# A change to a kernel

A Trainium2 kernel in Tile for eight cores. Each change is traced through the code before it is run; then its result is given, and at the end why.

## The inputs

From the reference program:

~~~python
D_MODEL = 1024
BATCH = 1
SEQ = 512
DEPTH = 1
EPS = 1e-6
GLA_HEADS = 4
GLA_DK = 64
GLA_DV = 128
GLA_GATE_RANK = 16
GLA_TAU = 16.0
GLA_CHUNK = 64
DSA_HEADS = 8
DSA_Q_RANK = 256
DSA_KV_RANK = 128
DSA_HEAD_DIM = 64
DSA_V_DIM = 64
IDX_HEADS = 8
IDX_DIM = 32
DSA_TOPK_MAX = 256
Q_BLOCK = 128
MLSTM_HEADS = 4
MLSTM_DQK = 64
MLSTM_DV = 128
MLSTM_CONV = 4
MLSTM_CHUNK = 64
N_EXPERTS = 64
TOP_K = 6
N_GROUPS = 8
TOPK_GROUPS = 4
EXPERT_FF = 256
SHARED_FF = 256
ROUTED_SCALE = 2.5
TOKEN_BLOCK = 128
GLA_QK = GLA_HEADS * GLA_DK
GLA_V = GLA_HEADS * GLA_DV
DSA_V = DSA_HEADS * DSA_V_DIM
MLSTM_QK = MLSTM_HEADS * MLSTM_DQK
MLSTM_V = MLSTM_HEADS * MLSTM_DV
IN_SIZES = (GLA_QK, GLA_QK, GLA_V, GLA_V, GLA_GATE_RANK,
            DSA_Q_RANK, DSA_KV_RANK, IDX_DIM, IDX_HEADS,
            MLSTM_QK, MLSTM_QK, MLSTM_V, MLSTM_HEADS, MLSTM_HEADS, MLSTM_V,
            3 * D_MODEL)
N_IN = sum(IN_SIZES)
kernel_name = 'hybrid_gla_dsa_mlstm_moe'
~~~

The reference program's inputs, by name, type and shape, before any split over the cores:

~~~text
x: bfloat16 [1, 512, 1024]
c: bfloat16 [1, 1024]
ada_w: bfloat16 [1, 1024, 6144]
ada_b: bfloat16 [1, 6144]
norm_mix: bfloat16 [1, 1024]
norm_ffn: bfloat16 [1, 1024]
w_in: bfloat16 [1, 1024, 6592]
gla_w_a2: bfloat16 [1, 16, 256]
gla_b_a: bfloat16 [1, 256]
gla_norm: bfloat16 [1, 512]
dsa_norm_q: bfloat16 [1, 256]
dsa_norm_kv: bfloat16 [1, 128]
dsa_w_uq: bfloat16 [1, 256, 8, 64]
dsa_w_uk: bfloat16 [1, 128, 8, 64]
dsa_w_uv: bfloat16 [1, 128, 8, 64]
dsa_w_qi: bfloat16 [1, 256, 8, 32]
mlstm_conv: bfloat16 [1, 4, 512]
mlstm_b_i: bfloat16 [1, 4]
mlstm_b_f: bfloat16 [1, 4]
mlstm_norm: bfloat16 [1, 512]
w_up_a: bfloat16 [1, 512, 1024]
w_up_b: bfloat16 [1, 512, 1024]
w_up_c: bfloat16 [1, 512, 1024]
w_o: bfloat16 [1, 1024, 1024]
router_w: bfloat16 [1, 1024, 64]
router_bias: bfloat16 [1, 64]
exp_w_gate: bfloat16 [1, 64, 1024, 256]
exp_w_up: bfloat16 [1, 64, 1024, 256]
exp_w_down: bfloat16 [1, 64, 256, 1024]
sh_w_gate: bfloat16 [1, 1024, 256]
sh_w_up: bfloat16 [1, 1024, 256]
sh_w_down: bfloat16 [1, 256, 1024]
norm_final: bfloat16 [1024]
~~~

## The kernel

This version passes the check below. Parts that the changes do not touch are left out, as marked.

~~~python
import ml_dtypes
import numpy as np
import concourse.bass as bass
import concourse.tile as tile
from concourse import mybir
F32 = mybir.dt.float32
BF = mybir.dt.bfloat16
F16 = mybir.dt.float16
I32 = mybir.dt.int32
ALU = mybir.AluOpType
ACT = mybir.ActivationFunctionType
AX = mybir.AxisListType
GROUPS = [list(range(8))]
NEG = -1.0e30
EPS = 1e-6
_DBG = None
def input_shard_spec():
    all8 = ("core_a", "core_b", "hbm")
# ... lines 19 to 27 stand in the diff
    cols = {}
    cols["ident"] = np.eye(128)
    cols["fold"] = (p[:, None] % 64 == p[None, :] % 64).astype(float)
    cols["off10"] = ((p[:, None] < 64) & (p[None, :] == p[:, None] + 64)).astype(float)
    lm = np.zeros((128, 7, 64))
    s = np.arange(64)[:, None]
    t = np.arange(64)[None, :]
    lm[:64, 0] = s == t
    for l in range(1, 7):
        b = 1 << l
        lm[:64, l] = (s // b == t // b) & (s % b < b // 2) & (t % b >= b // 2)
    cols["lmask"] = lm.reshape(128, 448)
    b4 = np.zeros((128, 4))
    b4[:4] = np.eye(4)
    cols["b4"] = b4
    cols["jm"] = (p[:, None] // 64 == np.arange(2)[None, :]).astype(float)
    hs = np.zeros((128, 2, 128))
# ... lines 45 to 47 left out
    cols["hsel"] = hs.reshape(128, 256)
    ca = np.zeros((128, 64))
    ca[:64] = np.where(s <= t, 0.0, NEG)
    cols["caus"] = ca
    sl = np.zeros((128, 4, 2, 64))
# ... lines 53 to 58 left out
    for k, v in cols.items():
        off[k] = (n, v.shape[1])
        n += v.shape[1]
        parts.append(v)
    return np.concatenate(parts, axis=1).astype(np.float32), off, sl[:2].reshape(2, 512)
def _core_table():
    p = np.arange(128)
    rows = []
    poss = []
    off = {}
    for r in range(8):
        cols = {}
        j = np.arange(256)[None, :]
        tt = (p % 64)[:, None]
        sidx = (p // 64)[:, None] * 256 + j
        cols["cmask"] = np.where(sidx <= 64 * r + tt, 0.0, NEG)
        rel = np.arange(512) - 64 * r
        poss.append(np.stack([rel // 16, rel % 16]))
        R = np.arange(8)
        tri = ((R[None, :] > R[:, None]) & (R[None, :] < r)).astype(float)
        cols["tri"] = np.broadcast_to(tri.reshape(1, 64), (128, 64))
# ... lines 80 to 86 stand in the diff
            off[k] = (n, v.shape[1])
            n += v.shape[1]
            parts.append(v)
        rows.append(np.concatenate(parts, axis=1))
    return np.stack(rows).astype(np.float32), off, np.stack(poss)
def kernel(tc, ins, outs):
    nc = tc.nc
    V, S, G, T = nc.vector, nc.scalar, nc.gpsimd, nc.tensor
    Q = nc.sync
    out = outs[0]
    ctab_np, coff, slope_np = _const_table()
    ptab_np, poff, pos_np = _core_table()
    ctab_d = nc.inline_tensor(ctab_np, name="ctab")
    ptab_d = nc.inline_tensor(ptab_np, name="ptab")
    fh_np = np.zeros((128, 2, 128))
    pp_ = np.arange(128)
    for s_ in range(2):
        fh_np[:, s_] = (pp_[:, None] // 64 == s_) & (pp_[:, None] % 64 == pp_[None, :] % 64)
    fh_d = nc.inline_tensor(fh_np.reshape(128, 256).astype(ml_dtypes.bfloat16), name="fhd")
# ... lines 106 to 111 stand in the diff
    from contextlib import ExitStack
    outer = ExitStack()
    with outer:
        P = outer.enter_context(tc.tile_pool(name="persist", bufs=1))
        PS = outer.enter_context(tc.tile_pool(name="psum", bufs=2, space=bass.MemoryType.PSUM))
        PJ = outer.enter_context(tc.tile_pool(name="psumj", bufs=2, space=bass.MemoryType.PSUM))
        PD = outer.enter_context(tc.tile_pool(name="psumd", bufs=4, space=bass.MemoryType.PSUM))
        def ps(dt=F32):
            n = 512 if dt == F32 else 1024
            return PS.tile([128, n], dt, tag="ps", name="ps")
        def pj2(dt=F32):
            return PJ.tile([128, 512], dt, tag="pj", name="pj")
        def pq4(dt=F32):
            n = 512 if dt == F32 else 1024
            return PD.tile([128, n], dt, tag="pd", name="pd")
        def dbg(name, ap):
            if _DBG is not None:
# ... lines 129 to 134 stand in the diff
            return SC.tile(shape, dt, tag="s2k", name=name)
        def allgather(*pairs):
            with tc.collective(replica_groups=GROUPS, shared_outs=[d for d, _ in pairs], sems=1) as c:
                (recv,) = c.sems
                inc = 0
                for d, s_ in pairs:
                    inc += c.remote_dma_broadcast_einops(d, s_, remote_sem=recv, repeat="R p f -> S p R f")
                c.wait_inc(recv, inc, acquire=[d for d, _ in pairs])
        def alltoall(dst, src_, pat):
            with tc.collective(replica_groups=GROUPS, shared_outs=[dst], sems=1) as c:
                (recv,) = c.sems
                inc = c.remote_dma_broadcast_einops(dst, src_, remote_sem=recv, rearrange=pat)
                c.wait_inc(recv, inc, acquire=[dst])
        ms = ExitStack()
        ET = mybir.EngineType
        ms.enter_context(tc.manual_schedule(engines={ET.PE, ET.Activation, ET.DVE, ET.SP, ET.Pool}))
        rows1 = M_.tile([22, 128], BF, name="rows1")
        identb = P.tile([128, 128], BF, name="identb")
        xn = M_.tile([67, 1024], BF, name="xn")
        xb = W("x")[0].rearrange("(b r) d -> b r d", b=8)
        Q.dma_start(identb[:], idb_d[:])
        S.dma_start(rows1[0:8, :], W("c")[0].rearrange("(a b) -> a b", b=128))
        S.dma_start(rows1[8:14, :], W("ada_b")[0].rearrange("(a b) -> a b", b=128))
        S.dma_start(rows1[14:22, :], W("norm_mix")[0].rearrange("(a b) -> a b", b=128))
        Q.dma_start(xn[0:64, :], xb[bass.ds(pid, 1), :, :].rearrange("o r d -> (o r) d"))
        adaw = []
        def adachunk(i):
            t_ = WS.tile([128, 8, 520], BF, tag="w", name="adaw")
            Q.dma_start(t_[:, :, 0:384], W("ada_w")[0].rearrange("(k p) n -> p k n", p=128)[:, :, i * 384:i * 384 + 384])
            adaw.append(t_)
        adachunk(0)
        adachunk(1)
        Q.dma_start(xn[64:67, :], xb[bass.ds((pid + 7) % 8, 1), 61:64, :].rearrange("o r d -> (o r) d"))
        win = W("w_in")[0].rearrange("(k p) n -> p k n", p=128)
        def wchunk(c0, c1, after=None):
            t_ = WS.tile([128, 8, 520], BF, tag="w", name="wch")
            if after is not None:
                S.copy(t_[0:1, 0, 0:1], after)
            Q.dma_start(t_[:, :, 0:c1 - c0], win[:, :, c0:c1])
            return t_
# ... lines 175 to 180 left out
        for k, c in rsrc:
            a = W(k)
# ... lines 183 to 192 left out
        G.dma_start(bif[:, 0:1], W("mlstm_b_i").rearrange("o h -> h o"))
        G.dma_start(bif[:, 1:2], W("mlstm_b_f").rearrange("o h -> h o"))
        G.dma_start(wa2[:], W("gla_w_a2")[0])
        G.dma_start(convw[:], W("mlstm_conv")[0].rearrange("k (a b) -> (k a) b", b=128))
        ctab = P.tile([128, ctab_np.shape[1]], F32, name="ctab")
        ptab = P.tile([128, ptab_np.shape[2]], F32, name="ptab")
# ... lines 199 to 205 left out
            o, w = coff[k]
            return ctab[:, o:o + w]
        def pc_(k):
            o, w = poff[k]
            return ptab[:, o:o + w]
        ident = cc_("ident")
        onest = P.tile([128, 128], F32, name="onest")
        G.memset(onest[:], 1.0)
        ones = onest[:]
        z = M_.tile([128, 3, 64], F32, name="z")
        G.memset(z[:, 2, :], 0.0)
        STM = M_.tile([128, 260], F32, name="STM")
# ... lines 218 to 224 stand in the diff
            with nc.named_scope("fl." + key):
                for _ in range(FILL.get(key, 0)):
                    T.matmul(t_[:, c0:c0 + 128], identb[:], identb[:], start=True, stop=True)
        def rsqrt(pool, name, src_, w, parts=128, scale=None, eps=EPS):
            va = pool.tile([parts, w], F32, name=name + "_var")
            r = pool.tile([parts, w], F32, name=name + "_r")
            t_ = pool.tile([parts, w], F32, name=name + "_t")
            if scale is None:
                V.tensor_scalar(va[:], src_, eps, None, op0=ALU.add)
            else:
                V.tensor_scalar(va[:], src_, scale, eps, op0=ALU.mult, op1=ALU.add)
            V.tensor_single_scalar(r[:].bitcast(I32), va[:].bitcast(I32), 1, op=ALU.logical_shift_right)
            V.tensor_scalar(r[:].bitcast(I32), r[:].bitcast(I32), -1.0, float(0x5F3759DF), op0=ALU.mult, op1=ALU.add)
            for _ in range(2):
                V.tensor_tensor(t_[:], r[:], r[:], op=ALU.mult)
                V.scalar_tensor_tensor(t_[:], t_[:], -0.5, va[:], op0=ALU.mult, op1=ALU.mult)
                V.scalar_tensor_tensor(r[:], t_[:], 1.5, r[:], op0=ALU.add, op1=ALU.mult)
# ... lines 242 to 244 left out
        pvt = ps(BF)
        T.transpose(pvt[:, 0:22], rows1[:], identb[0:22, 0:22])
        vec1 = P.tile([128, 22], F32, name="vec1")
        V.tensor_copy(vec1[:], pvt[:, 0:22])
        cst = M_.tile([128, 8], F32, name="cst")
        S.activation(cst[:], vec1[:, 0:8], ACT.Tanh, scale=0.5)
        S.activation(sqx[:], xn[:], ACT.Square, accum_out=ssq[:])
# ... lines 252 to 255 left out
        pmod = ps()
        fl("mod0", pmod, 128)
        for m in range(6):
            if m == 3:
                fl("mod1", pmod, 128)
# ... lines 261 to 264 left out
        V.tensor_reduce(mod_own[:], pmod[:, 0:12].rearrange("p (m two) -> p m two", two=2), axis=AX.X, op=ALU.add)
        V.scalar_tensor_tensor(mod_own[:], mod_own[:], 0.5, vec1[:, 8:14], op0=ALU.mult, op1=ALU.add)
        V.tensor_copy(wqi[0:1, 0, 0:1], mod_own[0:1, 0:1])
        Q.dma_start(wqi[:], W("dsa_w_qi")[0].rearrange("(k p) h d -> p k (h d)", p=128))
        Q.dma_start(wsm[:, :, 0:16], win[:, :, 1536:1552])
        Q.dma_start(wsm[:, :, 16:24], win[:, :, 3000:3008])
        Q.dma_start(ctab[:], ctab_d[:])
        mod = P.tile([128, 8, 6], F32, name="mod")
# ... lines 273 to 277 left out
        V.tensor_scalar(dg[:, 0, :], identb[0:67, 0:67], r1[:], None, op0=ALU.mult)
        V.scalar_tensor_tensor(dg[:, 1, :], identb[0:67, 0:67], r1[:], dg[:, 0, :], op0=ALU.mult, op1=ALU.subtract)
        pxr = [pq4(), pq4()]
        def pxs(k):
            return pxr[k // 4][:, (k % 4) * 67:(k % 4) * 67 + 67]
        fl("xT", pxr[1])
# ... lines 284 to 287 left out
        V.tensor_copy(kdup[:], w0[:, :, 384:416].unsqueeze(2).to_broadcast([128, 8, 4, 32]))
        wqd = M_.tile([128, 2, 8, 4, 32], BF, name="wqd", tag="a4")
        A1 = P.tile([128, 8], F32, name="A1")
# ... lines 291 to 294 left out
        for k in range(4):
            V.tensor_scalar(h[:, k, :], pxs(k), A1[:, k:k + 1], sh1[:, k:k + 1], op0=ALU.mult, op1=ALU.add)
            S.activation(h[:, k + 4, :], pxs(k + 4), ACT.Identity, scale=A1[:, k + 4:k + 5], bias=sh1[:, k + 4:k + 5])
        for hf in range(2):
            sl_ = slice(4 * hf, 4 * hf + 4)
            S.copy(HL[:, sl_, 0, :], h[:, sl_, 0:64])
# ... lines 301 to 303 left out
        pvt2 = ps(BF)
        T.transpose(pvt2[:, 0:NR], rows[0:NR, :], identb[0:NR, 0:NR])
        vec = P.tile([128, 64], F32, name="vec")
        S.copy(vec[:, 0:NR], pvt2[:, 0:NR])
        for k in range(2):
            V.tensor_copy(wqd[:, k], wqi[:, k, :].rearrange("p (h d) -> p h d", d=32).unsqueeze(2).to_broadcast([128, 8, 4, 32]))
# ... lines 310 to 316 left out
        def projA(wt, offs):
            pp = pj2()
# ... lines 319 to 321 left out
        def projF(wt):
            pp = pj2()
# ... lines 324 to 327 left out
        def projN(dst, wt):
            pp = pj2()
# ... lines 330 to 332 left out
            S.copy(dst, pp[0:64, :])
            S.copy(lo_[:], pp[64:128, :])
# ... lines 335 to 337 left out
        pk = pq4()
        fl("kk", pk, 128)
        accT(pk[:, 0:64], lambda k: kdup[:, k, :, :].rearrange("p a b -> p (a b)"))
        KKb = M_.tile([128, 64], BF, name="KKb")
        S.copy(KKb[:], pk[:, 0:64])
        for o in (32, 96):
            V.tensor_tensor(KKb[o:o + 32, :], pk[o:o + 32, 0:64], KKb[o:o + 32, :], op=ALU.subtract)
        KX = M_.tile([128, 8, 64], BF, name="KX")
        allgather((KX[:], KKb[:]))
        pj = pq4()
        for i in range(2):
            accT(pj[:, i * 64:i * 64 + 64], lambda k, i=i: w0[:, k, i * 128:i * 128 + 128])
        c3h = M_.tile([128, 3, 64], BF, name="c3h")
        c3l = M_.tile([128, 3, 64], BF, name="c3l")
        for i in range(2):
            S.activation(c3h[:, i, :], pj[:, i * 64:i * 64 + 64], ACT.Copy, scale=vec[:, i:i + 1])
            V.scalar_tensor_tensor(c3l[:, i, :], pj[:, i * 64:i * 64 + 64], vec[:, i:i + 1], c3h[:, i, :], op0=ALU.mult, op1=ALU.subtract)
        pw = ps()
        accT(pw[:, 64:128], lambda k: w0[:, k, 256:384])
        pqi = pq4()
        fl("qi", pqi)
# ... lines 359 to 367 left out
        S.copy(Qb[:], pqi[:])
# ... lines 369 to 371 left out
        for j in range(2):
            S.copy(wix[64 * j:64 * j + 64, :], pwv[0:64, :, j])
        w5 = wchunk(2488, 3000, Qb[0:1, 0:1])
        Q.dma_start(ptab[:], ptab_d[:][bass.ds(pid, 1), :, :].rearrange("o p n -> (o p) n"))
        ww = [wchunk(0, 512)]
        ckr = M_.tile([128, 64], F32, name="ckr")
        S.copy(ckr[:], pw[:, 64:128])
        S.copy(HH[:, :, 0, :], h[:, :, 64:67])
        V.tensor_tensor(HH[:, :, 1, :], h[:, :, 64:67], HH[:, :, 0, :], op=ALU.subtract)
        sq3 = M_.tile([128, 3, 64], F32, name="sq3")
        S.activation(sq3[:, 0:2, :], v4(pj[:, 0:128]), ACT.Square, scale=1.0 / 16)
        S.activation(sq3[:, 2, :], ckr[:], ACT.Square, scale=128.0 ** -0.5)
# ... lines 384 to 423 left out
        cum = M_.tile([128, 3, 64], F32, name="cum")
# ... lines 425 to 482 left out
        def g_topk():
# ... lines 484 to 502 left out
            eq = scr([128, 256], F32, "eq")
# ... lines 504 to 559 left out
        def g_att():
# ... lines 561 to 581 left out
            for g in range(4):
                pl = pls[g]
                V.tensor_reduce(sx[:, g, 0:1], pl[:], axis=AX.X, op=ALU.max, negate=True)
                pb = M_.tile([128, 512], F16, name="pb", bufs=4)
# ... lines 586 to 595 left out
            for st in range(4):
                pt_ = pts[st // 2]
                of = (st % 2) * 512
# ... lines 599 to 630 left out
        def g_proj():
            cw = M_.tile([128, 4, 4], F32, name="cw")
            pcw = PJ.tile([128, 1024], BF, tag="pj", name="pcw")
# ... lines 634 to 693 left out
            for c in range(6):
# ... lines 695 to 698 left out
                else:
                    nm = ("w_up_c", "w_up_a", "w_up_b")[c - 3]
                    t_ = WS.tile([128, 4, 1024], BF, tag="w", name=nm)
# ... lines 702 to 716 left out
        def g_ml():
            pa = ps()
# ... lines 719 to 750 left out
        def g_gla():
# ... lines 752 to 754 left out
            pt = ps()
# ... lines 756 to 764 left out
        def g_glai():
            for l in range(1, 7):
                b = 1 << l
                nb = 128 // b
# ... lines 769 to 789 left out
            for i in range(2):
                for j in range(2):
# ... lines 792 to 796 left out
                    sm = scr([64, 7, 64], F32, "sm")
# ... lines 798 to 805 left out
        def g_cml():
            STMA = o["STMA"]
            tri = pc_("tri").rearrange("p (a b) -> p a b", b=8)
            mt = M_.tile([4, 8, 8], F32, name="mt")
# ... lines 810 to 834 left out
            S.copy(wM[:], pwm[:, 0:16].rearrange("p (a b) -> p a b", b=8))
# ... lines 836 to 838 left out
            V.tensor_reduce(nst[:], nt[:], axis=AX.X, op=ALU.add)
            pd_ = M_.tile([128, 7, 2, 128], F32, name="pd1", tag="pd")
            G.tensor_tensor(pd_[:], STMA[:, 0:7, 0:256].rearrange("p r (i n) -> p r i n", i=2),
                            wM[:].rearrange("p i r -> p r i")[:, 0:7, :].unsqueeze(3).to_broadcast([128, 7, 2, 128]), op=ALU.mult)
            yield
            V.tensor_reduce(SS[:, 1, :, :].rearrange("p i n -> p (i n)"), pd_[:].rearrange("p r i n -> p (i n) r"), axis=AX.X, op=ALU.add)
            yield
        def g_cgl():
            STGA = o["STGA"]
            SS = o["SS"]
            tri = pc_("tri").rearrange("p (a b) -> p a b", b=8)
            tg = M_.tile([128, 2, 8, 8], F32, name="tg")
            for i in range(2):
                V.tensor_tensor(tg[:, i], tri, STGA[:, :, 256 + i].unsqueeze(1).to_broadcast([128, 8, 8]), op=ALU.mult)
                V.tensor_reduce(wG[:, i, :], tg[:, i], axis=AX.X, op=ALU.add)
            S.activation(wG[:], wG[:], ACT.Exp)
            yield
            V.tensor_tensor(wG[:], wG[:], pc_("ind").unsqueeze(1).to_broadcast([128, 2, 8]), op=ALU.mult)
            pd_ = M_.tile([128, 7, 2, 128], F32, name="pd0", tag="pd")
            G.tensor_tensor(pd_[:], STGA[:, 0:7, 0:256].rearrange("p r (i n) -> p r i n", i=2),
                            wG[:].rearrange("p i r -> p r i")[:, 0:7, :].unsqueeze(3).to_broadcast([128, 7, 2, 128]), op=ALU.mult)
            yield
            V.tensor_reduce(SS[:, 0, :, :].rearrange("p i n -> p (i n)"), pd_[:].rearrange("p r i n -> p (i n) r"), axis=AX.X, op=ALU.add)
            yield
        def head_out(key, name, pnum, gg, add_den):
            sqn = M_.tile([128, 256], F32, name=name + "_sq")
            S.activation(sqn[:], pnum[:, 0:256], ACT.Square, scale=128.0 ** -0.5)
            yield
            pst = ps()
            fl(key + "st", pst, 128)
# ... lines 869 to 871 left out
            if add_den is None:
# ... lines 873 to 881 left out
            pR = ps()
            fl(key + "R", pR)
# ... lines 884 to 889 left out
            S.copy(hl_[:, :, 0, :], v4(tt_[:]))
# ... lines 891 to 893 left out
        def g_mout():
            rexp, qcm, kcT, aw = o["rexp"], o["qcm"], o["kcT"], o["aw"]
            pb1 = ps()
            fl("O1", pb1)
# ... lines 898 to 901 left out
            V.tensor_tensor(Wm[:], aw[:, 0, :].unsqueeze(2).to_broadcast([64, 4, 64]),
                            pb1[0:64, 0:256].rearrange("p (h t) -> p h t", t=64), op=ALU.subtract)
            V.scalar_tensor_tensor(Wm[:], Wm[:], 0.0, cc_("caus")[0:64, :].unsqueeze(1).to_broadcast([64, 4, 64]),
# ... lines 905 to 907 left out
            psc = ps()
            fl("O2", psc)
# ... lines 910 to 922 left out
            pnum = pq4()
            fl("O3", pnum)
# ... lines 925 to 927 left out
            pden = ps()
# ... lines 929 to 938 left out
        def g_gout():
            po = pq4()
            fl("o1", po)
# ... lines 942 to 948 left out
        def g_up():
            for bi, (nm, key, gsec) in enumerate((("w_up_c", "ochl", 2), ("w_up_a", "oahl", 0))):
                wt = o[nm]
                hl_ = o[key]
                for hf in range(2):
                    pu = pj2()
                    fl("U%d" % (1 + 2 * bi + hf), pu)
                    sl_ = slice(4 * hf, 4 * hf + 4)
                    for i in range(4):
                        m = hf * 4 + i
                        for k in range(4):
                            for hl in range(2):
                                T.matmul(pu[:, i * 64:i * 64 + 64], wt[:, k, m * 128:m * 128 + 128], hl_[:, k, hl, :],
                                         start=(k == 0 and hl == 0), stop=(k == 3 and hl == 1))
                    dst = mix[:, sl_, :] if bi == 0 else scr([128, 4, 64], F32, "mxt")[:]
                    V.scalar_tensor_tensor(dst, o["gat"][:, 8 * gsec + 4 * hf:8 * gsec + 4 * hf + 4, :], 1.0, v4(pu[:, 0:256]),
# ... lines 965 to 968 left out
        xT = P.tile([128, 8, 64], F32, name="xT")
        g1h = P.tile([128, 8], F32, name="g1h")
        A2 = P.tile([128, 8], F32, name="A2")
        def g_misc():
            pxt = ps()
            for k in range(8):
                T.matmul(pxt[:, k * 64:k * 64 + 64], xn[0:64, k * 128:k * 128 + 128], identb[0:64, 0:64], start=True, stop=True)
            S.copy(xT[:], v4(pxt[:]))
# ... lines 977 to 980 left out
        gens = dict(T=g_topk(), Z=g_log(), K=g_kv(), L=g_lat(), A=g_att(), P=g_proj(), M=g_ml(), G=g_gla(), I=g_glai(),
                    m=g_cml(), g=g_cgl(), O=g_mout(), o=g_gout(), U=g_up(), X=g_misc())
        def emit(seq):
            for ch in seq.split():
                nrep = 1
                if ch[0].isdigit():
                    nrep, ch = int(ch[:-1]), ch[-1]
                for _ in range(nrep):
                    next(gens[ch])
        emit("K Z T T Z T T T P T T L Z T T P Z T M I T T P M I L G T P M L T M T A G T A T G T P m A A A P A I P A m I A g m g A O I P g O A I P I O O O o o O P o P o O o P U U U U X")
        wos = []
        for hf in range(2):
# ... lines 993 to 1014 stand in the diff
            pu = pq4()
            fl("ub%d" % hf, pu)
            sl_ = slice(4 * hf, 4 * hf + 4)
            for i in range(4):
                m = hf * 4 + i
                for k in range(4):
                    for hl in range(2):
                        T.matmul(pu[:, i * 64:i * 64 + 64], wt[:, k, m * 128:m * 128 + 128], obhl[:, k, hl, :],
                                 start=(k == 0 and hl == 0), stop=(k == 3 and hl == 1))
            yb = scr([128, 4, 64], F32, "yb")
            V.scalar_tensor_tensor(yb[:], gat[:, 8 + 4 * hf:12 + 4 * hf, :], 1.0, v4(pu[:, 0:256]), op0=ALU.add, op1=ALU.mult)
            V.tensor_tensor(mix[:, sl_, :], mix[:, sl_, :], yb[:], op=ALU.add)
            S.copy(mixhl[:, sl_, 0, :], mix[:, sl_, :])
            V.tensor_tensor(mixhl[:, sl_, 1, :], mix[:, sl_, :], mixhl[:, sl_, 0, :], op=ALU.subtract)
        x2 = P.tile([128, 8, 64], F32, name="x2")
        sq2 = scr([128, 8, 64], F32, "sq2")
        xa = scr([128, 8, 64], F32, "xa")
        pr2 = ps()
        pus = []
        for hf in range(2):
            pu = pq4()
            fl("wo%d" % hf, pu)
            pus.append(pu)
            for i in range(4):
                for k in range(8):
                    for hl in range(2):
                        T.matmul(pu[:, i * 64:i * 64 + 64], wos[hf][:, k, i * 128:i * 128 + 128], mixhl[:, k, hl, :],
                                 start=(k == 0 and hl == 0), stop=(k == 7 and hl == 1))
        for hf in range(2):
            sl_ = slice(4 * hf, 4 * hf + 4)
            pu = pus[hf]
            for m in range(4 * hf, 4 * hf + 4):
                V.scalar_tensor_tensor(x2[:, m, :], pu[:, (m % 4) * 64:(m % 4) * 64 + 64], g1h[:, m:m + 1], xT[:, m, :], op0=ALU.mult, op1=ALU.add)
            S.activation(sq2[:, sl_, :], x2[:, sl_, :], ACT.Square)
            if hf == 0:
                fl("rr0", pr2, 128)
            for m in range(4 * hf, 4 * hf + 4):
                T.matmul(pr2[:, 0:64], ones, sq2[:, m, :], start=(m == 0), stop=(m == 7))
            V.tensor_tensor(xa[:, sl_, :], x2[:, sl_, :], A2[:, sl_].unsqueeze(2).to_broadcast([128, 4, 64]), op=ALU.mult)
# ... lines 1054 to 1060 stand in the diff
            for k in range(4 * hf, 4 * hf + 4):
                if hf == 0:
                    S.activation(h2h[:, k, :], xa[:, k, :], ACT.Identity, bias=sh2[:, k:k + 1])
                else:
                    V.tensor_scalar(h2h[:, k, :], xa[:, k, :], sh2[:, k:k + 1], None, op0=ALU.add)
        H2 = P.tile([128, 8, 8, 64], BF, name="H2")
# ... lines 1067 to 1128 stand in the diff
            V.tensor_copy(ghi[:], pgt[:, 0:64])
# ... lines 1130 to 1184 stand in the diff
        ysq = X.tile([128, 8, 64], F32, name="ysq")
        pss = pj2()
        pts = [PJ.tile([128, 512], F32, tag="pj", name="ptr")]
        pieces = [(0, 2), (2, 4), (4, 6), (6, 7), (7, 8)]
        YRs = []
        def down(a, b):
# ... lines 1191 to 1200 stand in the diff
            YRs.append(YR)
        def reduce_(i):
            a, b = pieces[i]
            n_ = (b - a) * 64
            pr = ps()
            for r in range(8):
                T.matmul(pr[:, 0:n_], identb[:], YRs[i][:, r, :, :].rearrange("p a t -> p (a t)"), start=(r == 0), stop=(r == 7))
            for d in range(a, b):
                V.scalar_tensor_tensor(yt[:, d, :], pr[:, (d - a) * 64:(d - a) * 64 + 64], g2[:, d:d + 1], xb2[:, d, :],
                                       op0=ALU.mult, op1=ALU.add)
            S.activation(ysq[:, a:b, :], yt[:, a:b, :], ACT.Square)
            for d in range(a, b):
                if d == 4:
                    pts.append(pq4())
# ... lines 1215 to 1223 left out
        r3 = rsqrt(X, "r3", pss[0:64, 0:1], 1, 64, 1.0 / 1024)
        outv = out[0].rearrange("(r t) d -> t r d", t=64)
        for hf in range(2):
            if hf:
                V.tensor_scalar(on[:, 512:1024], pts[1][0:64, :], r3[:], None, op0=ALU.mult)
            else:
                S.activation(on[:, 0:512], pts[0][0:64, :], ACT.Copy, scale=r3[:])
        allgather((OA[:], on[:]))
        nc.sync.dma_start(outv, OA[:])
        ms.close()
        x_stack.close()
~~~

## The check

Each version is built for the chip and then run in the instruction-level simulator with its race detector on. The run must end, and the outputs must be finite and agree with the reference within bounds. A version can fail by a data race, a semaphore race, a deadlock, NaN or inf, wrong values, a read of memory that it has not written, or a refusal by the build. The simulator fills memory that was never written with NaN and refuses most reads of bytes that still belong to an earlier tile. Tile gives a tile its slot at its first write; tiles of one tag take their slots in the order in which the code first writes them, while other ready work may be reordered; a deadlock over slots is found when the kernel is built. The race detector takes semaphore waits and drains, with what follows from them, as order. Queue order serves between TensorE's matmuls and transposes, except in the row-tile case below; on another engine it does not order a compute instruction's write after an earlier compute instruction's read, whatever the distance. It also counts as data races, when nothing orders them, two engines on one PSUM bank and 32-partition quadrant, reads included; two matmuls from different row tiles of one tiling mode into one bank and quadrant; and two Pool instructions in which different Q7 cores both read or both write the same 16 partitions, the cores being counted from each operand's start partition. A wait on an engine's compute instruction covers its earlier compute instructions. Most reads of SBUF or PSUM bytes last written under another tensor's name are refused, padding included.

## Change 1, to the kernel above

~~~diff
--- before.py
+++ after.py
@@ -19,9 +19,6 @@
     return {
         "ada_w": (None, None, all8),
         "ada_b": (None, all8),
-        "exp_w_gate": (None, all8, None, None),
-        "exp_w_up": (None, all8, None, None),
-        "exp_w_down": (None, all8, None, None),
     }
 def _const_table():
     p = np.arange(128)
@@ -80,7 +77,7 @@
         cols["ind"] = np.broadcast_to((R < r).astype(float)[None], (128, 8))
         cols["negm"] = np.broadcast_to(np.where(R < r, 0.0, NEG)[None], (128, 8))
         cols["halo"] = np.full((128, 1), float(r > 0))
-        cols["selE"] = ((p % 64)[:, None] == 8 * r + R[None, :]).astype(float)
+        cols["selE"] = ((p % 64)[:, None] == r + 8 * R[None, :]).astype(float)
         n = 0
         parts = []
         for k, v in cols.items():
@@ -106,6 +103,16 @@
     idb_d = nc.inline_tensor(np.eye(128).astype(ml_dtypes.bfloat16), name="idb")
     slope_d = nc.inline_tensor(slope_np.astype(ml_dtypes.bfloat16), name="slope")
     pos_d = nc.inline_tensor(pos_np.astype(ml_dtypes.bfloat16), name="posd")
+    mt_np = np.zeros((128, 28), np.float32)
+    mt_np[:, 0:8] = pp_[:, None] + 1 + 128 * np.arange(8)[None, :]
+    mt_np[:, 8:16] = np.arange(8)[None, :]
+    mt_np[:, 16:20] = 128 * np.arange(4)[None, :]
+    mt_np[:6, 20:26] = np.arange(6)[:, None] < np.arange(6)[None, :]
+    mt_np[:6, 26] = np.arange(6)
+    mt_np[:6, 27] = 1.0
+    mt_d = nc.inline_tensor(mt_np, name="mtab")
+    tok_d = nc.inline_tensor(np.arange(512).reshape(1, 512).astype(np.float16), name="tokd")
+    h2d = nc.dram_tensor("h2d", [512, 1024], BF)
     pid = nc.sync.partition_id()
     def W(name):
         return ins[name]
@@ -129,6 +136,7 @@
                 _DBG(nc, name, ap)
         wst_stack = ExitStack()
         WS = outer.enter_context(tc.tile_pool(name="wstream", bufs=4))
+        L_ = outer.enter_context(tc.tile_pool(name="late", bufs=1))
         M_ = wst_stack.enter_context(tc.tile_pool(name="mixer", bufs=1))
         SC = wst_stack.enter_context(tc.tile_pool(name="scratch", bufs=4))
         def scr(shape, dt, name):
@@ -218,7 +226,7 @@
         G.memset(STM[:, 258:260], 0.0)
         E = M_.tile([128, 7, 2, 64], F32, name="E")
         G.memset(E[:, 0, :, :], 0.0)
-        identh = M_.tile([128, 128], F16, name="identh")
+        identh = P.tile([128, 128], F16, name="identh")
         G.tensor_copy(identh[:], identb[:])
         FILL = {}
         def fl(key, t_, c0=0):
@@ -993,22 +1001,23 @@
             wo = WS.tile([128, 8, 512], BF, tag="w", name="wo")
             Q.dma_start(wo[:], W("w_o")[0].rearrange("(k p) n -> p k n", p=128)[:, :, hf * 512:hf * 512 + 512])
             wos.append(wo)
-        rw = M_.tile([128, 8, 64], BF, name="rw")
+        rw = L_.tile([128, 8, 64], BF, name="rw")
         Q.dma_start(rw[:], W("router_w")[0].rearrange("(k p) n -> p k n", p=128))
-        rbb = M_.tile([64, 64], BF, name="rbb")
+        rbb = L_.tile([64, 64], BF, name="rbb")
         Q.dma_start(rbb[:], W("router_bias")[0:1, :].broadcast_to([64, 64]))
-        shgu = M_.tile([128, 8, 512], BF, name="shgu", tag="stma")
-        Q.dma_start(shgu[:, :, 0:256], W("sh_w_gate")[0].rearrange("(k p) n -> p k n", p=128))
-        Q.dma_start(shgu[:, :, 256:512], W("sh_w_up")[0].rearrange("(k p) n -> p k n", p=128))
-        shd = M_.tile([128, 2, 1024], BF, name="shd", tag="a4")
-        Q.dma_start(shd[:], W("sh_w_down")[0].rearrange("(k p) n -> p k n", p=128))
+        mt = L_.tile([128, 28], F32, name="mt")
+        Q.dma_start(mt[:], mt_d[:])
+        wgs = W("exp_w_gate")[0].rearrange("(i c) (k p) n -> c i p k n", c=8, p=128)
+        wus = W("exp_w_up")[0].rearrange("(i c) (k p) n -> c i p k n", c=8, p=128)
+        wds = W("exp_w_down")[0].rearrange("(i c) (k p) n -> c i p k n", c=8, p=128)
+        def mine(src_, i):
+            return src_[bass.ds(pid, 1), i, :, :, :].rearrange("o p k n -> p (o k) n")
         ews = []
-        def eload_(e):
+        for i in range(2):
             t_ = WS.tile([128, 8, 520], BF, tag="w", name="ewt")
-            Q.dma_start(t_[:, :, 0:256], W("exp_w_gate")[0, e].rearrange("(k p) n -> p k n", p=128))
-            Q.dma_start(t_[:, :, 256:512], W("exp_w_up")[0, e].rearrange("(k p) n -> p k n", p=128))
+            Q.dma_start(t_[:, :, 0:256], mine(wgs, i))
+            Q.dma_start(t_[:, :, 256:512], mine(wus, i))
             ews.append(t_)
-        eload_(0)
         wt, obhl, gat = o["w_up_b"], o["obhl"], o["gat"]
         mixhl = M_.tile([128, 8, 2, 64], BF, name="mixhl", tag="hl2")
         for hf in range(2):
@@ -1054,7 +1063,7 @@
         dbg("x2", x2[:].rearrange("p a b -> p (a b)"))
         r2 = rsqrt(M_, "r2", pr2[:, 0:64], 64, 128, 1.0 / 1024)
         h2h = P.tile([128, 8, 64], BF, name="h2h")
-        h2l = M_.tile([128, 8, 64], BF, name="h2l")
+        h2l = L_.tile([128, 8, 64], BF, name="h2l")
         for hf in range(2):
             sl_ = slice(4 * hf, 4 * hf + 4)
             V.tensor_tensor(xa[:, sl_, :], xa[:, sl_, :], r2[:].unsqueeze(1).to_broadcast([128, 4, 64]), op=ALU.mult)
@@ -1067,62 +1076,74 @@
         allgather((H2[:].rearrange("p r k t -> p r (k t)"), h2h[:].rearrange("p k t -> p (k t)")))
         for k in range(8):
             V.scalar_tensor_tensor(h2l[:, k, :], xa[:, k, :], sh2[:, k:k + 1], h2h[:, k, :], op0=ALU.add, op1=ALU.subtract)
-        def eload(e, after=None):
-            t_ = WS.tile([128, 8, 520], BF, tag="w", name="ewt")
-            if after is not None:
-                V.tensor_copy(t_[0:1, 0, 0:1], after)
-            Q.dma_start(t_[:, :, 0:256], W("exp_w_gate")[0, e].rearrange("(k p) n -> p k n", p=128))
-            Q.dma_start(t_[:, :, 256:512], W("exp_w_up")[0, e].rearrange("(k p) n -> p k n", p=128))
-            ews.append(t_)
-        eload(1, h2l[0:1, 7, 0:1])
-        eload(2)
+        ptk = ps(BF)
+        for k in range(8):
+            T.transpose(ptk[0:64, k * 128:k * 128 + 128], h2h[:, k, :], identb[:])
+        hts_ = WS.tile([128, 8, 520], BF, tag="w", name="hts")
+        hts = hts_[0:64, 0:2, 0:512]
+        S.copy(hts, ptk[0:64, :].rearrange("p (a b) -> p a b", a=2))
+        with tc.collective(replica_groups=GROUPS, shared_outs=[h2d[:]], sems=1) as c:
+            (recv,) = c.sems
+            inc = c.remote_dma_broadcast_einops(h2d[:].rearrange("(r t) (a b) -> r t a b", t=64, a=2), hts, remote_sem=recv,
+                                                repeat="R t a b -> S R t a b")
+            c.wait_inc(recv, inc, acquire=[h2d[:]])
+        wst_stack.close()
+        x_stack = ExitStack()
+        X2 = x_stack.enter_context(tc.tile_pool(name="moe", bufs=1, reuse_waits="tile"))
+        b_stack = ExitStack()
+        X = b_stack.enter_context(tc.tile_pool(name="blocks", bufs=1, reuse_waits="tile"))
+        shgu = WS.tile([128, 8, 520], BF, tag="w", name="shgu")
+        EW = X.tile([128, 6, 8, 512], BF, name="EW")
+        WD = X.tile([128, 6, 2, 1024], BF, name="WD")
+        wdd = X2.tile([128, 2, 2, 1024], BF, name="wdd")
+        shd = X.tile([128, 2, 1024], BF, name="shd")
+        tokio = X.tile([128, 512], F16, name="tokio")
+        V.tensor_copy(EW[0:1, 0, 0, 0:1], h2l[0:1, 7, 0:1])
+        for i in range(6):
+            Q.dma_start(EW[:, i, :, 0:256], mine(wgs, i + 2))
+            Q.dma_start(EW[:, i, :, 256:512], mine(wus, i + 2))
+            if i == 1:
+                Q.dma_start(tokio[:], tok_d[:].broadcast_to([128, 512]))
+                Q.dma_start(shgu[:, :, 0:256], W("sh_w_gate")[0].rearrange("(k p) n -> p k n", p=128))
+                Q.dma_start(shgu[:, :, 256:512], W("sh_w_up")[0].rearrange("(k p) n -> p k n", p=128))
+                Q.dma_start(shd[:], W("sh_w_down")[0].rearrange("(k p) n -> p k n", p=128))
+        for i in range(6):
+            Q.dma_start(WD[:, i, :, :], mine(wds, i + 2))
+        for i in range(2):
+            Q.dma_start(wdd[:, i, :, :], mine(wds, i))
         prt = ps()
-        fl("rt", prt, 128)
         for k in range(8):
             for i, hsrc in enumerate((h2h, h2l)):
                 T.matmul(prt[0:64, 0:64], hsrc[:, k, :], rw[:, k, :], start=(k == 0 and i == 0), stop=(k == 7 and i == 1))
-        sc_ = M_.tile([64, 64], F32, name="sc_")
+        sc_ = L_.tile([64, 64], F32, name="sc_")
         S.activation(sc_[:], prt[0:64, 0:64], ACT.Exp, scale=-1.0)
         V.tensor_scalar(sc_[:], sc_[:], 1.0, None, op0=ALU.add)
         V.reciprocal(sc_[:], sc_[:])
-        sel = M_.tile([64, 64], F32, name="sel")
+        sel = L_.tile([64, 64], F32, name="sel")
         V.tensor_tensor(sel[:], sc_[:], rbb[:], op=ALU.add)
-        g8 = M_.tile([64, 8, 8], F32, name="g8")
+        g8 = L_.tile([64, 8, 8], F32, name="g8")
         for g in range(8):
             V.max(g8[:, g, :], sel[:, 8 * g:8 * g + 8])
-        gsc = M_.tile([64, 24], F32, name="gsc")
+        gsc = L_.tile([64, 24], F32, name="gsc")
         V.tensor_tensor(gsc[:, 0:8], g8[:, :, 0], g8[:, :, 1], op=ALU.add)
         V.max(gsc[:, 8:16], gsc[:, 0:8])
         V.tensor_scalar(gsc[:, 16:24], gsc[:, 0:8], gsc[:, 11:12], None, op0=ALU.is_ge)
         V.tensor_scalar(gsc[:, 16:24], gsc[:, 16:24], -NEG, NEG, op0=ALU.mult, op1=ALU.add)
         V.tensor_tensor(sel[:].rearrange("p (g e) -> p g e", e=8), sel[:].rearrange("p (g e) -> p g e", e=8),
                         gsc[:, 16:24].unsqueeze(2).to_broadcast([64, 8, 8]), op=ALU.add)
-        t8 = M_.tile([64, 16], F32, name="t8")
+        t8 = L_.tile([64, 16], F32, name="t8")
         V.max(t8[:, 0:8], sel[:])
-        gtd = M_.tile([64, 2, 64], F32, name="gtd")
+        gtd = L_.tile([64, 2, 64], F32, name="gtd")
         gts = gtd[:, 0, :]
         V.scalar_tensor_tensor(gts, sel[:], t8[:, 5:6], sc_[:], op0=ALU.is_ge, op1=ALU.mult, accum_out=t8[:, 8:9])
         V.reciprocal(t8[:, 9:10], t8[:, 8:9])
         V.tensor_scalar(gts, gts, t8[:, 9:10], 2.5, op0=ALU.mult, op1=ALU.mult)
         dbg("gts", gts)
         V.tensor_copy(gtd[:, 1, :], gts)
-        psh = pj2()
-        fl("sh", psh, 256)
-        for m in range(4):
-            for k in range(8):
-                T.matmul(psh[:, m * 64:m * 64 + 64], shgu[:, k, m * 128:m * 128 + 128], h2h[:, k, :],
-                         start=(k == 0), stop=(k == 7))
-        shs = P.tile([128, 128], F32, name="shs")
-        S.activation(shs[:], psh[:, 0:128], ACT.Tanh, scale=0.5)
-        shg = P.tile([128, 256], F32, name="shg")
-        S.copy(shg[:], psh[:, 0:256])
-        G.tensor_scalar(shs[:], shs[:], 0.5, 0.5, op0=ALU.mult, op1=ALU.add)
-        G.tensor_tensor(shs[:], shs[:], shg[:, 0:128], op=ALU.mult)
-        sha = P.tile([128, 2, 64], BF, name="sha")
-        G.tensor_tensor(sha[:].rearrange("p a t -> p (a t)"), shs[:], shg[:, 128:256], op=ALU.mult)
         gsend = P.tile([128, 64], BF, name="gsend")
         ghi = P.tile([128, 64], BF, name="ghi")
         GT = P.tile([128, 8, 64], BF, name="GT")
+        GTf = GT[:].rearrange("p r t -> p (r t)")
         def gate_exchange():
             pgt = ps()
             T.transpose(pgt[:, 0:64], gtd[:].rearrange("p a e -> p (a e)"), ident[0:64, 0:64])
@@ -1130,55 +1151,217 @@
             V.tensor_copy(gsend[0:64, :], ghi[0:64, :])
             V.tensor_tensor(gsend[64:128, :], pgt[64:128, 0:64], ghi[64:128, :], op=ALU.subtract)
             allgather((GT[:], gsend[:]))
-        X = None
-        x_stack = ExitStack()
+        AT = X2.tile([128, 2, 2, 512], BF, name="AT")
         sgs = {}
-        def ffn(e, f):
+        def ffn(e, f, part):
             wt_ = ews[e]
-            pg = pq4()
-            pu = pq4()
-            for k in range(8):
-                T.matmul(pg[:], wt_[:, k, f * 128:f * 128 + 128], H2[:, :, k, :], start=(k == 0), stop=(k == 7))
-            for k in range(8):
-                T.matmul(pu[:], wt_[:, k, 256 + f * 128:256 + f * 128 + 128], H2[:, :, k, :], start=(k == 0), stop=(k == 7))
-            sg = P.tile([128, 512], F32, name="sg", tag="sg", bufs=4)
-            S.activation(sg[:], pg[:], ACT.Silu)
-            V.tensor_tensor(sg[:], sg[:], pu[:], op=ALU.mult)
-            sgs[e, f] = sg
+            if part == 0:
+                pg = pq4()
+                for k in range(8):
+                    T.matmul(pg[:], wt_[:, k, f * 128:f * 128 + 128], H2[:, :, k, :], start=(k == 0), stop=(k == 7))
+                sg = X.tile([128, 512], F32, name="sg", tag="sg", bufs=3)
+                S.activation(sg[:], pg[:], ACT.Silu)
+                sgs[e, f] = sg
+            else:
+                pu = pq4()
+                for k in range(8):
+                    T.matmul(pu[:], wt_[:, k, 256 + f * 128:256 + f * 128 + 128], H2[:, :, k, :], start=(k == 0), stop=(k == 7))
+                V.tensor_tensor(sgs[e, f][:], sgs[e, f][:], pu[:], op=ALU.mult)
+        selb = X.tile([128, 2, 128], BF, name="selb")
+        G.tensor_copy(selb[:], pc_("selE")[:, 0:2].unsqueeze(2).to_broadcast([128, 2, 128]))
+        selS = X.tile([128, 6], BF, name="selS")
+        G.tensor_copy(selS[:], pc_("selE")[:, 2:8])
         def gating(e):
-            pgb = ps()
-            T.matmul(pgb[:], selb[:, e, :], GT[:].rearrange("p r t -> p (r t)"), start=True, stop=True)
+            pgb = pj2()
+            T.matmul(pgb[:], selb[:, e, :], GTf, start=True, stop=True)
             for f in range(2):
                 V.tensor_tensor(AT[:, e, f, :], sgs.pop((e, f))[:], pgb[:], op=ALU.mult)
-        ffn(0, 0)
-        ffn(0, 1)
+        QG = X.tile([6, 2, 512], F16, name="QG")
+        msk = X.tile([6, 512], F32, name="msk")
+        cum = X.tile([6, 512], F32, name="cum")
+        sm = X.tile([6, 16], F32, name="sm")
+        eq = X.tile([6, 8], F32, name="eq")
+        eqh = X.tile([6, 8], F16, name="eqh")
+        eqb = X.tile([6, 8, 128], F16, name="eqb")
+        ei = X.tile([1, 9], I32, name="ei")
+        GI = X2.tile([128, 8, 512], BF, name="GI")
+        YB = X2.tile([128, 8, 1024], BF, name="YB")
+        nblk, base = sm[:, 4:5], sm[:, 5:6]
+        def count():
+            pgo = ps()
+            T.matmul(pgo[0:6, :], selS[:], GTf, start=True, stop=True)
+            V.tensor_single_scalar(msk[:], pgo[0:6, :], 0.0, op=ALU.is_gt)
+            S.copy(QG[:, 1, :], pgo[0:6, :])
+            V.tensor_tensor_scan(cum[:], msk[:], msk[:], 0.0, op0=ALU.add, op1=ALU.max)
+            V.tensor_scalar(sm[:, 0:4], mt[0:6, 16:20], cum[:, 511:512], None, op0=ALU.is_lt)
+            V.tensor_reduce(nblk, sm[:, 0:4], axis=AX.X, op=ALU.add)
+        def place():
+            pb = ps()
+            T.matmul(pb[0:6, 0:1], mt[0:6, 20:26], nblk, start=True, stop=True)
+            V.tensor_copy(base, pb[0:6, 0:1])
+            V.tensor_scalar(sm[:, 6:7], base, 128.0, None, op0=ALU.mult)
+            V.scalar_tensor_tensor(QG[:, 0, :], cum[:], sm[:, 6:7], msk[:], op0=ALU.add, op1=ALU.mult)
+            V.tensor_tensor(sm[:, 7:8], base, nblk, op=ALU.add)
+            V.tensor_scalar(sm[:, 8:16], mt[0:6, 8:16], base, None, op0=ALU.is_ge)
+            V.scalar_tensor_tensor(eq[:], mt[0:6, 8:16], sm[:, 7:8], sm[:, 8:16], op0=ALU.is_lt, op1=ALU.mult)
+            V.tensor_copy(eqb[:], eq[:].unsqueeze(2).to_broadcast([6, 8, 128]))
+        def which():
+            pe = ps()
+            T.matmul(pe[0:1, 0:8], mt[0:6, 26:27], eq[:], start=True, stop=True)
+            T.matmul(pe[0:1, 8:9], mt[0:6, 27:28], nblk, start=True, stop=True)
+            V.tensor_copy(ei[:], pe[0:1, 0:9])
+        xgs = {}
+        def spread(b):
+            pbc = ps()
+            T.matmul(pbc[:], eqb[:, b, :], QG[:, 0, :], start=True, stop=True)
+            pgc = ps()
+            T.matmul(pgc[:], eqb[:, b, :], QG[:, 1, :], start=True, stop=True)
+            junk = X.tile([128, 512], F16, name="junk", tag="junk", bufs=1)
+            idf = X.tile([128, 1], F32, name="idf", tag="idf", bufs=2)
+            idi = X.tile([128, 1], I32, name="idi", tag="idi", bufs=8)
+            V.scalar_tensor_tensor(junk[:], pbc[:], mt[:, b:b + 1], tokio[:], op0=ALU.is_equal, op1=ALU.mult, accum_out=idf[:])
+            V.tensor_copy(idi[:], idf[:])
+            gbc = X.tile([128, 512], F16, name="gbc", tag="gbc", bufs=2)
+            S.copy(gbc[:], pgc[:])
+            V.scalar_tensor_tensor(GI[:, b, :], pbc[:], mt[:, b:b + 1], gbc[:], op0=ALU.is_equal, op1=ALU.mult)
+            xg = X.tile([128, 1024], BF, name="xg", tag="xg", bufs=3)
+            G.indirect_dma_start(xg[:], None, h2d[:], bass.IndirectOffsetOnAxis(ap=idi[:], axis=0))
+            xgs[b] = xg
+        st = {}
+        WHY = "position of one of the six experts, a sum over a one-hot column"
+        def stA(b):
+            pxt = PJ.tile([128, 1024], BF, tag="pj", name="pxt")
+            xg = xgs.pop(b)
+            for k in range(8):
+                T.transpose(pxt[:, k * 128:k * 128 + 128], xg[:, k * 128:k * 128 + 128], identb[:])
+            xt = X.tile([128, 1024], BF, name="xt", tag="xt", bufs=2)
+            S.copy(xt[:, 0:512], pxt[:, 0:512])
+            V.tensor_copy(xt[:, 512:1024], pxt[:, 512:1024])
+            st["x", b] = xt
+        def stB(b):
+            e = nc.values_load(ei[0:1, b:b + 1], engines=[ET.PE], min_val=0, max_val=5, skip_runtime_bounds_check_because=WHY)
+            st["e", b] = e
+            xt = st.pop(("x", b))
+            pa = pq4()
+            for k in range(8):
+                T.matmul(pa[:], xt[:, k * 128:k * 128 + 128], EW[:, bass.ds(e, 1), k, :].rearrange("p o n -> p (o n)"),
+                         start=(k == 0), stop=(k == 7))
+            act(b, pa, None)
+        def act(b, pa, gate):
+            sg = X.tile([128, 256], F32, name="sgb", tag="sgb", bufs=2)
+            S.activation(sg[:], pa[:, 0:256], ACT.Silu)
+            ab = X.tile([128, 256], BF, name="ab", tag="ab", bufs=2)
+            if gate is None:
+                V.tensor_tensor(ab[:], sg[:], pa[:, 256:512], op=ALU.mult)
+            else:
+                V.scalar_tensor_tensor(ab[:], sg[:], gate, pa[:, 256:512], op0=ALU.mult, op1=ALU.mult)
+            st["a", b] = ab
+        def stC(b):
+            ab = st.pop(("a", b))
+            pt = ps(BF)
+            for f in range(2):
+                T.transpose(pt[:, f * 128:f * 128 + 128], ab[:, f * 128:f * 128 + 128], identb[:])
+            at = X.tile([128, 256], BF, name="at", tag="at", bufs=2)
+            V.tensor_copy(at[:], pt[:, 0:256])
+            st["t", b] = at
+        def stD(b):
+            at = st.pop(("t", b))
+            e = st.pop(("e", b))
+            for hf in range(2):
+                py = pq4()
+                for f in range(2):
+                    T.matmul(py[:], at[:, f * 128:f * 128 + 128],
+                             WD[:, bass.ds(e, 1), f, hf * 512:hf * 512 + 512].rearrange("p o n -> p (o n)"),
+                             start=(f == 0), stop=(f == 1))
+                if hf:
+                    V.tensor_copy(YB[:, b, 512:1024], py[:])
+                else:
+                    S.copy(YB[:, b, 0:512], py[:])
+        def crowded():
+            gtk = X.tile([128, 4, 6], F32, name="gtk")
+            V.memset(GI[:].rearrange("p b t -> p (b t)"), 0.0)
+            for j in range(4):
+                pk = ps()
+                T.matmul(pk[:, 0:6], QG[:, 1, j * 128:j * 128 + 128], identh[0:6, 0:6], start=True, stop=True)
+                V.tensor_copy(gtk[:, j, :], pk[:, 0:6])
+                V.tensor_copy(GI[:, j, j * 128:j * 128 + 128], identb[:])
+            for j in range(4):
+                pys = [pj2(), pj2()]
+                xt = X.tile([128, 1024], BF, name="xt", tag="xt", bufs=2)
+                V.tensor_copy(xt[:].rearrange("p (k r t) -> p k r t", k=8, r=2), H2[:, 2 * j:2 * j + 2, :, :].rearrange("p r k t -> p k r t"))
+                for e in range(6):
+                    pa = pq4()
+                    for k in range(8):
+                        T.matmul(pa[:], xt[:, k * 128:k * 128 + 128], EW[:, e, k, :], start=(k == 0), stop=(k == 7))
+                    act(e, pa, gtk[:, j, e:e + 1])
+                    stC(e)
+                    at = st.pop(("t", e))
+                    for hf in range(2):
+                        for f in range(2):
+                            T.matmul(pys[hf][:], at[:, f * 128:f * 128 + 128], WD[:, e, f, hf * 512:hf * 512 + 512],
+                                     start=(e == 0 and f == 0), stop=(e == 5 and f == 1))
+                for hf in range(2):
+                    S.copy(YB[:, j, hf * 512:hf * 512 + 512], pys[hf][:])
+        ffn(0, 0, 0)
+        ffn(0, 0, 1)
         gate_exchange()
-        eload(3)
+        ffn(0, 1, 0)
+        ffn(0, 1, 1)
+        ffn(1, 0, 0)
+        count()
+        ffn(1, 0, 1)
+        place()
+        gating(0)
+        ffn(1, 1, 0)
+        which()
+        spread(0)
+        ffn(1, 1, 1)
+        spread(1)
+        psh = pj2()
+        for m in range(4):
+            for k in range(8):
+                T.matmul(psh[:, m * 64:m * 64 + 64], shgu[:, k, m * 128:m * 128 + 128], h2h[:, k, :],
+                         start=(k == 0), stop=(k == 7))
+        shs = X.tile([128, 128], F32, name="shs")
+        S.activation(shs[:], psh[:, 0:128], ACT.Silu)
+        sha = X.tile([128, 2, 64], BF, name="sha")
+        V.tensor_tensor(sha[:].rearrange("p a t -> p (a t)"), shs[:], psh[:, 128:256], op=ALU.mult)
+        spread(2)
+        spread(3)
+        gating(1)
         psd = pj2()
         for m in range(8):
             for k in range(2):
                 T.matmul(psd[:, m * 64:m * 64 + 64], shd[:, k, m * 128:m * 128 + 128], sha[:, k, :], start=(k == 0), stop=(k == 1))
-        wst_stack.close()
-        X = x_stack.enter_context(tc.tile_pool(name="moe", bufs=1))
-        AT = X.tile([128, 8, 2, 512], BF, name="AT")
-        wds = X.tile([128, 8, 2, 1024], BF, name="wds")
-        selb = X.tile([128, 8, 128], BF, name="selb")
-        G.tensor_copy(selb[:], pc_("selE").unsqueeze(2).to_broadcast([128, 8, 128]))
-        xb2 = X.tile([128, 8, 64], F32, name="xb2")
+        xb2 = X2.tile([128, 8, 64], F32, name="xb2")
         for m in range(8):
             V.scalar_tensor_tensor(xb2[:, m, :], psd[:, m * 64:m * 64 + 64], g2[:, m:m + 1], x2[:, m, :], op0=ALU.mult, op1=ALU.add)
+        stA(0)
+        spread(4)
+        stA(1)
+        stB(0)
+        spread(5)
+        for b in range(1, 8):
+            if b + 1 < 8:
+                stA(b + 1)
+            stB(b)
+            if b + 5 < 8:
+                spread(b + 5)
+            stC(b - 1)
+            if b > 1:
+                stD(b - 2)
+        stC(7)
+        stD(6)
+        stD(7)
+        nb = nc.values_load(ei[0:1, 8:9], engines=[ET.PE, ET.Activation, ET.DVE], min_val=0, max_val=24,
+                            skip_runtime_bounds_check_because="six experts of at most four blocks each")
+        with tc.If(nb > 8):
+            crowded()
+        b_stack.close()
+        X = x_stack.enter_context(tc.tile_pool(name="tail", bufs=1, reuse_waits="tile"))
         nfd = X.tile([128, 8, 128], F32, name="nfd")
         for m in range(8):
             G.tensor_scalar(nfd[:, m, :], ident, vv("norm_final")[:, m:m + 1], None, op0=ALU.mult)
-        for e in range(1, 8):
-            for f in range(2):
-                ffn(e, f)
-            gating(e - 1)
-            if e + 3 < 8:
-                eload(e + 3)
-            for ee in range(2 * e - 2, min(2 * e, 8)):
-                Q.dma_start(wds[:, ee, :, :], W("exp_w_down")[0, ee].rearrange("(k p) n -> p k n", p=128))
-        gating(7)
         on = X.tile([64, 1024], BF, name="on")
         OA = X.tile([64, 8, 1024], BF, name="OA")
         yt = X.tile([128, 8, 64], F32, name="yt")
@@ -1191,10 +1374,12 @@
             Y = X.tile([128, b - a, 512], BF, name="Y", tag="Y%d" % (b - a), bufs=2)
             for d in range(a, b):
                 py = pq4()
-                for e in range(8):
+                for e in range(2):
                     for f in range(2):
-                        T.matmul(py[:], wds[:, e, f, d * 128:d * 128 + 128], AT[:, e, f, :],
-                                 start=(e == 0 and f == 0), stop=(e == 7 and f == 1))
+                        T.matmul(py[:], wdd[:, e, f, d * 128:d * 128 + 128], AT[:, e, f, :],
+                                 start=(e == 0 and f == 0), stop=False)
+                for b_ in range(8):
+                    T.matmul(py[:], YB[:, b_, d * 128:d * 128 + 128], GI[:, b_, :], start=False, stop=(b_ == 7))
                 S.copy(Y[:, d - a, :], py[:])
             YR = X.tile([128, 8, b - a, 64], BF, name="YR", tag="YR%d" % (b - a), bufs=2)
             alltoall(YR[:], Y[:].rearrange("p a (s t) -> p a s t", t=64), "R p a S t -> S p R a t")
~~~

### Trace

1. The diff, hunk by hunk.
 - Spec: the three expert weights are no longer sharded.
 - `selE`: expert `r + 8*R` instead of `8*r + R`.
 - New constants `mt_np`, `tok_d`, and DRAM tensor `h2d` [512,1024] BF.
 - Pool `L_` is added; `identh` moves to `P`.
 - Loads: `rw`, `rbb`, `mt` go to `L_`; two `ewt` tiles are loaded by `pid`.
 - `h2l` moves to `L_`.
 - `ptk`, `hts` (tag `w`) and a broadcast into `h2d`; `wst_stack.close()` comes earlier; pools `X2`, `X`; loads of `EW`, `WD`, `wdd`, `shd`, `shgu`.
 - Routing tiles move to `L_`; the shared expert is computed later.
 - Dense `ffn` for two experts; blocks of 128 tokens for six; `crowded()` under `tc.If`; tail pool `X`.
 - `down`: two dense experts plus eight `YB`/`GI` products.

2. Do weights and gates name the same experts? `"(i c) ... -> c i p k n"` with c=8 gives row `8*i + pid`. `selE` column R picks gate row `r + 8R`. Dense i=0,1 use `selb` columns 0 and 1; `EW[:, i]` holds `i+2`, and `selS` holds columns 2 to 7. Core 3: dense experts 3 and 11, blocks 19 to 59. All agree. The register `pid` belongs to `nc.sync`, and every `mine(...)` load is issued on `Q`.

3. Early close of the mixer pools. Which later reads could still name an `M_` or `SC` tile? `xa` ends at the `h2l` loop and `r2` in the loop before it; both precede the close. `h2l`, `rw`, `rbb`, `sc_`, `sel`, `g8`, `gsc`, `t8`, `gtd` are now in `L_`; `identh`, `x2`, `H2`, `h2h`, `GT` are in `P`. `sh2` and `g2` come from left-out lines, but the old code read `g2` after its own close. The name `cum` is rebound only after the generators are finished. No stale read is found.

4. Tag `w`, four slots. The visible tail order is w_up_c, w_up_a, w_up_b, wo0, wo1, ewt0, ewt1, hts, shgu. With w_up_b in slot 2: wo0 3, wo1 0, ewt0 1, ewt1 2, hts 3, shgu 0. ewt1 needs the `ub` matmuls, which come after it in the text, yet they need no later `Q` load. hts follows the last wo0 matmul. The sources and readers of these tiles cannot form a cycle.

5. Broadcast into DRAM. `hts` is [64,2,512], the target view [8,64,2,512], pattern `"R t a b -> S R t a b"`, the same form as `"R p f -> S p R f"`. `ptk` is 64×1024 BF, 2 KiB, one bank; all eight transposes write it before the copy. `wait_inc(... acquire=[h2d[:]])` orders the later gathers after every core's rows. Each of 512 rows is written, 64 per core.

6. Block placement by numbers. Suppose counts 50, 130, 0, 40, 60, 20: `nblk` counts 128*j < count, so 1,2,0,1,1,1. The strict triangle gives `base` 0,1,3,3,4,5. Expert 1's tokens get slots 129 to 258. `mt[:, b]` is p+1+128b, so block 1 matches 129 to 256 and block 2 the rest. `eq` column 2 is one-hot at 1, and `ei[2]`=1. Blocks 6 and 7: `eq` is zero, `pbc` zero, no match because mt is at least 1; `idi`=0, `GI`=0, `YB` is finite from token 0. Unselected tokens have slot 0 and never match. F16 is exact for integers to 2048 and eight blocks end at 1024; token numbers end at 511.

7. First reads. `eqh` is never written and never read. `QG[:,1]` is written by `count()`, `QG[:,0]` by `place()`, both before `spread(0)`. `ei` all nine entries are written in `which()`, before the first `values_load`. The second `start=True` in `pe`'s bank clears bits of a finished group only, and data stays, as the Trainium skill's PSUM page says. `YB` and `GI` have all eight blocks written by `spread(0..7)` and `stD(0..7)`.

8. Slots of `xg`, three buffers. `spread(0..2)` fill them; does `spread(3)`, standing before `stA(0)`, lock? Its gather on Pool waits for xg0, read by `stA(0)` on TensorE. Between them TensorE has `spread(3)`'s two matmuls, `gating(1)` and `psd`, none waiting on Pool; no Pool instruction is needed by `stA(0)`. The slot is taken at the first write, so TensorE continues and frees it. `spread(4)` likewise waits on `stA(1)`, `spread(5)` on `stA(2)`; last trip, `spread(7)` at b=2 waits on `stA(4)` at b=3. No cycle. `sg` with three: the fourth, (1,1), follows `gating(0)`, which frees two.

9. PSUM in `stA`: `S.copy(xt[:, 0:512], pxt[:, 0:512])` beside `V.tensor_copy(xt[:, 512:1024], pxt[:, 512:1024])` reads one bank from two engines, which counts as a race unless ordered. Both name one tile, and Tile serializes two engines on one bank within a tensor; `psh` and `pa` close the same way. GpSimd touches only SBUF tiles and DMA here. Every VectorE instruction has at most one PSUM tensor input (`pbc` with `tokio` or `gbc`).

10. Operand types. Matmul pairs: BF/BF for `selS`, `selb`, `YB`/`GI`; F16/F16 for `eqb`/`QG` and `QG`/`identh`; F32/F32 for `mt`. Widths are at most 512. `junk` is F16, but its accumulator `idf` is F32, so the sum itself is not low precision.

11. `crowded()` under `nb > 8`. The loads cover PE, Activation and DVE, exactly the engines it uses. `pys` takes both `pj` slots, `pa` rotates over four, `stC` over two `ps`. `GI` is zeroed, then blocks 0 to 3 become the identity, so `YB[:, j]` lands on its own 128 tokens; `YB` 4 to 7 meet zeros. If not taken, the earlier values stand. Both paths are right.

12. Space. `X` plus `X2` sum near 147 KiB (EW 48, WD 24, YB 16, wdd, GI 8 each, the rest about 43); `w` takes 32.5; `L_` about 4. `P` is partly left out (H2 8, tables about 6, others), perhaps 22. About 205 of roughly 208 KiB, but the total cannot be closed. The tail pool opens after `blocks` closes and is smaller. This remains the largest doubt.

13. `down`: `start` only at e=0, f=0, stop at b_=7; 4 + 8 matmuls into one bank, one group. The gates are within BF rounding, and shared-expert Silu equals the old tanh form.

14. Forecast: no certain fault is found. The riskiest new access is the gather of `h2d` by `idi` into three `xg` slots; `acquire=[h2d[:]]` and the independence of TensorE from Pool close it. The doubts left are SBUF space and the builder's handling of the conditional block. A pass is expected.

Verdict before the run: it passes the check (chance of passing: 66 in 100).

### Result

The version passed the check.

## Why change 1 passed

A near version deadlocked:

~~~text
concourse.bass_interp.DeadlockException: Deadlock detected!
Tile sg_2373 (needed by I-2374, InstActivation from kernel.py::1163) is waiting for a slot of tag 'sg' (without tag= or offset=, a tile's tag is its name) of pool 'blocks' (bufs=3); all of that tag's slots are held by sg_2285, sg_2315, sg_2336.
Tile ps_2405 (needed by I-2406, InstMatmult from kernel.py::1216) is waiting for a slot of tag 'ps' (without tag= or offset=, a tile's tag is its name) of pool 'psum' (bufs=2); all of that tag's slots are held by ps_2379, ps_2381.
If the tiles on a line above must be live at the same time, raise bufs= for their tag or give some of them another tag.
[cut]
~~~

From that version to this one:

~~~diff
--- before.py
+++ after.py
@@ -1312,4 +1312,5 @@
         ffn(1, 0, 1)
         place()
+        gating(0)
         ffn(1, 1, 0)
         which()
@@ -1327,5 +1328,4 @@
         V.tensor_tensor(sha[:].rearrange("p a t -> p (a t)"), shs[:], psh[:, 128:256], op=ALU.mult)
         spread(2)
-        gating(0)
         spread(3)
         gating(1)
~~~

The tightest place is tag `sg` with `bufs=3`, while the dense experts need four tiles: (0,0), (0,1), (1,0), (1,1). `gating(0)` reads the first two in `sgs.pop((e, f))[:]`. Here it stands before `ffn(1, 1, 0)`, so two slots can come free before the fourth Silu.

The near version had `gating(0)` after `spread(2)`. Its message shows the fourth tile, `sg_2373`, waiting at `I-2374`, an InstActivation, with all three slots held by `sg_2285`, `sg_2315`, `sg_2336`. `tc.manual_schedule` lists Activation, so that stuck Silu likely also holds back `S.copy(gbc[:], pgc[:])` of `spread(0)`. Its `pbc` and `pgc` then stay live, likely `ps_2379` and `ps_2381`, and `ps_2405`, likely the first matmul of `spread(1)`, finds both `ps` slots taken. TensorE stops there, short of the `gating(0)` matmul that would lead to the release of `sg`.

The rule comes from the message and the code: a tile waits while all slots of its tag are held, so the last readers of at least one of those slots must not stand behind that wait in the engines' fixed order. The build finds this, so no program reaches a chip.

The trace in hindsight. The forecast was right. Step 8 decided it: "the fourth, (1,1), follows `gating(0)`, which frees two" is exactly the order the near version lacked, since there `gating(0)` came later.

Step 8 is false in "no Pool instruction is needed by `stA(0)`": it transposes `xg0`, which the Pool gather of `spread(0)` fills. That gather stands before the one of `spread(3)`, so the absence of a cycle still holds. Step 14 repeats it as "the independence of TensorE from Pool"; TensorE needs earlier gathers.

Recounted and sound: `spread(7)` at b=2 against `stA(4)` at b=3; slots 129 to 258; 147 KiB for `X` plus `X2`.

Step 12's "perhaps 22" for `P` was a guess over left-out lines. The pass settles space and the build of the conditional block; whether the arm itself ran is not shown.

To carry over. When a tag has fewer slots than the tiles written to it under a fixed engine order, check that the last readers of at least one slot do not stand behind the write that needs it in the engines' fixed order, directly or through what that wait holds back. Follow what the blocked engine holds back in other tags.
